# A change to a kernel

A Trainium2 kernel in raw Bass. Each change is traced through the code before it is run; then its result is given, and at the end why.

## The inputs

From the reference program:

~~~python
D_MODEL = 1024
BATCH = 1
SEQ = 256
DEPTH = 1
CONV_CH = D_MODEL // 2
CONV_K = 31
CONV_GROUPS = 8
POOL_CH = D_MODEL // 2
POOL_WINDOWS = (2, 4, 8, 16)
N_POOL_GROUPS = len(POOL_WINDOWS)
POOL_GROUP_CH = POOL_CH // N_POOL_GROUPS
POOL_GROUP_OUT = D_MODEL // N_POOL_GROUPS
N_BRANCH = 2
COL_A_VAL = CONV_CH
COL_A_GATE = 2 * CONV_CH
COL_POOL = 2 * CONV_CH + POOL_CH
COL_GATE_A = COL_POOL + D_MODEL
IN_COLS = COL_POOL + N_BRANCH * D_MODEL
D_FF = ((8 * D_MODEL // 3 + 127) // 128) * 128
FFN_K = 3
ALPHA = (2.0 * DEPTH) ** 0.25
BETA = (8.0 * DEPTH) ** -0.25
LN_EPS = 1e-5
N_MOD = 6
DEPTH_2 = 2
N_MIXERS = 3
GDN_DK = 128
GDN_DV = 128
GDN_HEADS = D_MODEL // GDN_DK
GDN_CONV = 4
GDN_CHUNK = 64
GDN_QK = GDN_HEADS * GDN_DK
GDN_V = GDN_HEADS * GDN_DV
GDN_IN = 2 * GDN_QK + 2 * GDN_V + 2 * GDN_HEADS
MOBA_DH = 128
MOBA_HEADS = D_MODEL // MOBA_DH
MOBA_BLOCK = 256
MOBA_TOPK = 3
MOBA_QBLOCK = 16
ROPE_THETA = 500000.0
ROPE_DIMS = MOBA_DH // 4
RET_DK = 256
def setup_inputs(seed=0):
    out = dict(first_inputs(seed))
    for name, value in second_inputs(seed + 1).items():
        if name != "x":
            out[name + "_2"] = value
    return out
def setup_inputs(seed=0):
    import zlib
    import numpy as np
    out = dict(_drawn_inputs(seed))
    spreads = {}
    factors = {'b_ada': 8.0,
     'b_dw_a': 8.0,
     'ln_a_g': 8.0,
     'ln_a_b': 49.013,
     'pool_scale': 8.0,
     'b_dw_f': 8.0,
     'a_norm_g_2': 22.712}
    for name, (base, spread) in spreads.items():
        noise = np.random.default_rng([zlib.crc32(name.encode()), seed]).standard_normal(out[name].shape)
        drawn = base * np.exp(spread * noise) if base else spread * noise
        out[name] = jnp.asarray(drawn.astype(out[name].dtype))
    for name, factor in factors.items():
        out[name] = (out[name] * factor).astype(out[name].dtype)
    return out
~~~

## The kernel

This version passes the check below. Parts that the changes do not touch are left out, as marked.

~~~python
from contextlib import ExitStack
import numpy as np
import concourse.bass as bass
from concourse import mybir
F = mybir.dt.float32
FR = mybir.dt.float32r
ALU = mybir.AluOpType
ACT = mybir.ActivationFunctionType
AX = mybir.AxisListType
P = 128
S = 256
D = 1024
NC = D // P
FF = 22
# ... lines 15 to 19 left out
RAW = 11
# ... lines 21 to 49 left out
ATT_BANK = {what: 4 + i % 4 for i, what in enumerate(ATT)}
ATT_OUT = {"tile": lambda n: ("qk_out", n), "s": lambda n: ("smax", (n, 1)), "t": lambda n: ("probT", n),
           "a": lambda n: ("att_lo", n)}
ATT_FREE = {what: ATT_OUT[ATT[i - 4][0]](ATT[i - 4][1]) for i, what in enumerate(ATT) if i > 3}
# ... lines 54 to 56 left out
def stream_plan():
# ... lines 58 to 81 left out
    for i, u in enumerate(w):
# ... lines 83 to 89 left out
PLAN = stream_plan()
UNITS = [u for u in PLAN if u[0] != "ada"]
UNIT = {u: j for j, u in enumerate(UNITS)}
PLACE = [i for i, u in enumerate(PLAN) if u[0] != "ada"]
# ... lines 94 to 107 left out
def delta_order(do):
# ... lines 109 to 170 left out
    tile(16, [step, then("state", 0)], [step])
    tile(17, [step, then("carry", 0)], [step, then("vturn", 1), then("vturn", 3)])
    tile(18, [step, then("solve", 2)], [step])
    tile(19, [then("qk", 0)], [then("solve", 1)])
    tile(20, [then("qsum", 0)], [then("state", 1), then("qk", 1)])
    tile(21, [then("o", 0)], [then("carry", 1), then("qsum", 1), then("gsq", 0)])
    tile(22, [then("o", 1), then("gsq", 1), then("gate", 0, 1)])
    tile(23, [then("qk", 2), then("solve", 3)], [then("gturn", 0), then("gturn", 1), then("qsum", 2)])
    do["last"]()
    do["gout"](0)
    do["qk"](3)
    do["o"](2)
    do["gout"](1)
    do["qsum"](3)
    do["gsq"](2)
    do["gate"](2)
    do["gout"](2)
    do["o"](3)
    do["gturn"](2)
    do["gsq"](3)
    do["gate"](3)
    do["gout"](3)
    do["gout"](4)
    do["gturn"](3)
    for k in range(5, 8):
        do["gout"](k)
SHARED = {"first_norm": ("xbn", "xmv", "xrs", "xstat", "xn_v", "xT_v"), "first_act": ("silu_c", "xsd", "xn_a", "xT_a"),
          "pool": ("win_sum", "win", "pool_edge", "pool_rest", "mean_pool", "pooled"),
          "softmax": ("smax", "sneg", "psum", "prob"), "rotary": ("rope", "roped"),
          "softplus": ("soft", "gg", "gcum", "nbeg", "sdec"),
          "rule_pe": ("kturn_mm", "kk", "turnT_mm", "P_mm", "T_mm", "TT_mm", "rv_mm", "vn_mm", "state_mm",
                      "carry_mm", "qss_mm", "qk", "o_mm", "gturn_mm"),
# ... lines 203 to 209 stand in the diff
class Marks:
    def __init__(self, make):
        self.make, self.sems, self.place, self.count, self.counting = make, {}, {}, {}, True
    def sem(self, name):
        name = SEM_OF.get(name, name)
        if name not in self.sems:
            self.sems[name] = self.make("s_" + name)
        return self.sems[name]
    def up(self, name, key=0):
        chain = SEM_OF.get(name, name)
        n = self.count[chain] = self.count.get(chain, 0) + 1
        if self.counting:
            assert (name, key) not in self.place, (name, key)
            self.place[name, key] = n
        assert self.place[name, key] == n, (name, key)
        return self.sem(name), 1
    def at(self, name, key=0):
        return self.sem(name), 1 if self.counting else self.place[name, key]
    def ready(self):
        self.count, self.counting = {}, False
class Waits:
    def __init__(self, g):
        self.g, self.passed = g, {}
    def wait_ge(self, sem, value):
        if self.passed.get(sem.name, 0) < value:
            self.passed[sem.name] = value
            self.g.wait_ge(sem, value)
class Counting:
    def wait_ge(self, sem, value):
        return self
    def then_inc(self, sem, value):
        return self
# ... lines 242 to 244 left out
    tensor_reduce = reciprocal = stream_shuffle = tensor_tensor_reduce = memset = dma_start = bn_stats = bn_aggr = matmul
def program(nc, wts, head, vecs, csts, rows, xtok, xT, low_dram, inv_dram, out):
    with ExitStack() as ctx:
# ... lines 248 to 274 left out
        sm = sb("sm", [P, 256])
# ... lines 276 to 278 left out
        bank = [ctx.enter_context(nc.psum_tensor(f"ps{i}", [P, 512], F)) for i in range(8)]
# ... lines 280 to 286 left out
        up, at = marks.up, marks.at
        raws = [sem(f"s_raw{i}") for i in range(RAW)]
        s_vec, s_cst, s_x, s_out, s_first = sem("s_vec"), sem("s_cst"), sem("s_x"), sem("s_out"), sem("s_first")
        s_rows_in = sem("s_rows_in")
# ... lines 291 to 313 left out
        def smv(o, n=2):
            return sm[:, o:o + 8 * n].rearrange("p (c n) -> p c n", c=n)
# ... lines 316 to 327 left out
        tm, tT, rv, vn = groups(B[0]), groups(B[1]), groups(h), groups(vb)
        og = tT
        lm = [Z[:, a:a + 1024].rearrange("p (c i s) -> p c i s", c=2, i=4) for a in (3072, 4096)]
        qsq = crow[:, :].rearrange("p (u i s) -> p u i s", u=2, i=2)
        kss, ks, qss, mo, ocf = (smv(o) for o in (176, 192, 208, 224, 240))
        blk_low, blk_inv = ev[:, 0, :], blk[:, 0, :]
        tm_blk = st[:, 0, :].rearrange("p (n j) -> p n j", n=16)
        blk_of = eps[:, 8:16]
        bm = [blk_low.rearrange("p (j i) -> p i j", j=16), blk_inv.rearrange("p (i j) -> p i j", i=16)]
        def blocks(v, lv, side):
            return v.rearrange("p i (b h m) -> p i b h m", h=2, m=1 << lv)[:, :, :, side, :]
        def two(t, u):
            q, i = u // 2, u % 2 * 2
            return t.rearrange("p (c q) i s -> p c q i s", c=2)[:, :, q, i:i + 2, :]
        def turned_out(nid, k):
            return bank[OUT_BANKS[nid][k // 2]][:, (k % 2) * S:(k % 2) * S + S]
        def tokens_by(v, c, q):
            return v[:, c, 4 * q:4 * q + 4].unsqueeze(2).to_broadcast([P, 4, P])
        def tile_bank(n):
            return 4 + n % 3 if n < 8 else n % 3
        def by_two(b):
            return bank[b][:, :].rearrange("p (c i s) -> p c i s", c=2, i=2)
        zt = B[5][:, :, :].rearrange("p a b -> p (a b)").rearrange("p (c n) -> p c n", c=2)
        ss = Z[:, 3072:4096].rearrange("p (g i s) -> p g i s", g=2, i=4)
        pm = ev[:, :, :].rearrange("p a b -> p (a b)").rearrange("p (g i s) -> p g i s", g=2, i=4)
        qq, kk_, sw = B[2], B[3], B[4]
        pr = B[0][:, :, :].rearrange("p a b -> p (a b)").rearrange("p (h s) -> p h s", h=8)
        p0 = B[1][:, 0:4, :].rearrange("p a b -> p (a b)").rearrange("p (h s) -> p h s", h=8)
        pT3 = B[4][:, :, :].rearrange("p a b -> p (a b)")[:, 0:1536].rearrange("p (h s) -> p h s", h=4)
        stat = smv(176, 8)
        vv = B[5][:, :, :].rearrange("p a b -> p (a b)").rearrange("p (c n) -> p c n", c=2)
        ofin = h[:, :, :].rearrange("p a b -> p (a b)").rearrange("p (c n) -> p c n", c=2)
        nt = B[0][:, :, :].rearrange("p a b -> p (a b)").rearrange("p (c n) -> p c n", c=2)
        half_ev = ev[:, :, :].rearrange("p a b -> p (a b)").rearrange("p (c n) -> p c n", c=2)
        row_gb = B[2][:, :, :].rearrange("p a b -> p (a b)").rearrange("p (r n) -> p r n", r=2)
        fst, fmv, frs, fnm = (sm[:, a:b].rearrange("p (c n) -> p c n", c=2) for a, b in ((0, 24), (24, 28), (28, 30), (30, 32)))
        mg, xs, ga, yb = B[1], B[2], B[4], B[5]
        xt = B[4][:, :, :].rearrange("p a b -> p (a b)").rearrange("p (c n) -> p c n", c=2)
        xh = B[5]
        yt = B[2][:, :, :].rearrange("p a b -> p (a b)").rearrange("p (c n) -> p c n", c=2)
        xst, xmv, xrs, xnm = sm[:, 0:24].rearrange("p (c n) -> p c n", c=2), sm[:, 24:28], sm[:, 28:30], sm[:, 30:31]
        POOL_BANKS = (6, 6, 7, 7, 5, 5, 6, 6)
        X1_V, H2_V = (0, 1), (0, 1, 4, 5)
        PE_TAPS = list(range(15, 31))
        TAPS_AT = {n: t for n, t in zip(range(1, 13), (1, 1, 1, 2, 2, 1, 2, 2, 1, 1, 1, 1))}
        def sync(g, s):
            g.dma_start(first[:, :], head).then_inc(s_first, 16)
            for c in range(2):
                g.dma_start(xt[:, c, :], xtok[c]).then_inc(s_xtok[c], 16)
            for i in range(len(PLAN)):
                if i == 32:
                    g.dma_start(vec[:, :], vecs).then_inc(s_vec, 16)
                elif i == 36:
                    g.dma_start(cst[:, :], csts).then_inc(s_cst, 16)
                elif i == 40:
                    g.dma_start(xa[:, :, :], xT).then_inc(s_x, 16)
                if i >= RAW:
                    kind, n = PLAN[i - RAW]
                    if kind == "ada":
                        s.wait_ge(*at("ada", n))
                    else:
                        s.wait_ge(*at("lo", UNIT[kind, n]))
                g.dma_start(raw[:, i % RAW, :], wts[i]).then_inc(raws[i % RAW], 16)
                if PLAN[i] == ("w131", 8):
                    s.wait_ge(*at("scores", 7))
                    g.dma_start(B[2][:, :, :].rearrange("p a b -> p (a b)"), rows).then_inc(s_rows_in, 16)
                if PLAN[i][0] == "gdn" and PLAN[i][1] in DELTA_AT:
                    what, q = DELTA_AT[PLAN[i][1]]
                    if what == "low":
                        s.wait_ge(*at("low", (0, q)))
                        s.wait_ge(*at("low", (1, q)))
                        for b in range(4):
                            d = slice(16 * b, 16 * b + 16)
                            g.dma_start(low_dram[q, :, b].rearrange("n i j -> i n j"),
                                        lm[q][d, :, :, d].rearrange("p c i s -> p (c i) s")).then_inc(s_low[q], 16)
                    elif what == "blk":
                        s.wait_ge(s_low[0], 128)
                        s.wait_ge(s_low[1], 128)
                        g.dma_start(blk_low, low_dram.rearrange("q n b i j -> (q n b) (i j)")).then_inc(s_blk, 16)
                    elif what == "inv":
                        s.wait_ge(*at("inv", 15))
                        g.dma_start(inv_dram.rearrange("q n b i j -> (q n b) (i j)"), blk_inv).then_inc(s_inv, 16)
                    else:
                        s.wait_ge(s_inv, 16)
# ... lines 412 to 418 stand in the diff
        def gpsimd(g, s):
            g.memset(idle[:, :].bitcast(F), 1.0).then_inc(*up("fill", "idle"))
            g.memset(ones[:, 0, :], 1.0 / 1024).then_inc(*up("fill", "1024"))
            g.memset(ones[:, 1, :], 1.0 / 512).then_inc(*up("fill", "512"))
            g.memset(ones[:, 2, :], 1.0).then_inc(*up("fill", "one"))
            g.memset(eps[:, 0:1], LN_EPS).then_inc(*up("fill", "eps"))
            g.memset(eps[:, 2:3], LN_EPS / ALPHA2 ** 2).then_inc(*up("fill", "eps_a"))
# ... lines 426 to 431 stand in the diff
                for _ in range(n):
                    g.matmul(bank[b][:, 0:S], idle[:, 0:P], idle[:, :], start=True, stop=True, skip_group_check=True)
            def three(o, wh, wl, xh, xl, first, last, flip=False):
                for n, (a, b) in enumerate(((wh, xh), (wh, xl), (wl, xh))):
                    l, r = (b, a) if flip else (a, b)
                    m = g.matmul(o, l, r, start=first and n == 0, stop=last and n == 2, skip_group_check=True)
                return m
            def tile(kind, n, b, h_of, free=None):
                j = UNIT[kind, n]
                wh, wl = slot(j)
                if free:
                    s.wait_ge(*free)
                s.wait_ge(*at("lo", j))
                for k in range(8):
                    if h_of in BY_TOKENS:
                        s.wait_ge(*at("hl", (h_of, part_of(k), 0)))
                        s.wait_ge(*at("hl", (h_of, part_of(k), 1)))
                    else:
                        s.wait_ge(*at("hl", (h_of, k)))
                    m = three(bank[b][:, 0:S], wh[:, k * P:k * P + P], wl[:, k * P:k * P + P], hh[:, k, :], hl[:, k, :],
                              k == 0, k == 7)
                m.then_inc(*up("unit", j))
            def first_tiles(units, banks, h_of, frees=()):
                for f in frees:
                    s.wait_ge(*f)
                for k in range(8):
                    s.wait_ge(*at("hl", (h_of, k)))
                    for (kind, n), b in zip(units, banks):
                        j = UNIT[kind, n]
                        wh, wl = slot(j)
                        s.wait_ge(*at("lo", j))
                        m = three(bank[b][:, 0:S], wh[:, k * P:k * P + P], wl[:, k * P:k * P + P], hh[:, k, :],
                                  hl[:, k, :], k == 0, k == 7)
                        if k == 7:
                            m.then_inc(*up("unit", j))
            def rows_in(kind, k, b0, xh, xl, made, first, last, frees=()):
                j = UNIT[kind, k]
                wh, wl = slot(j)
# ... lines 470 to 473 left out
                for n in range(8):
                    m = three(acc(b0, n), wh[:, n * P:n * P + P], wl[:, n * P:n * P + P], xh, xl, first and n % 2 == 0,
                              last)
                    if last and n in (1, 3, 5):
                        m.then_inc(*up("acc", (kind, n // 2)))
                m.then_inc(*up("unit", j))
# ... lines 480 to 520 left out
            for n in range(8):
                if n == 2:
                    j = UNIT["pool", 0]
                    wh, wl = slot(j)
                    s.wait_ge(*at("lo", j))
                    for i in range(8):
                        s.wait_ge(*(at("gate_a", (1, 3, 7)[i // 2]) if i < 6 else at("yb", 1)))
                        s.wait_ge(*at("pooled", i // 2))
                        m = three(acc(POOL_BANKS[i], i % 2), wh[:, i * P:i * P + P], wl[:, i * P:i * P + P], fh[:, i // 2, :],
                                  fl[:, i // 2, :], i % 2 == 0, True)
                        if i % 2:
                            m.then_inc(*(up("unit", j) if i == 7 else up("yb_mm", i)))
# ... lines 533 to 559 left out
                    s.wait_ge(*made(k))
                    for c in range(2):
                        m = g.transpose(bank[TOK_BANKS[nid][2 * c + k // 4]][:, (k % 4) * P:(k % 4) * P + P],
                                        xa[:, k, c * P:c * P + P], ident)
                    if k in (3, 7):
                        m.then_inc(*up("tok_in", (nid, k // 4)))
            def turn_out(nid):
                for half in range(2):
                    for c in range(2):
                        s.wait_ge(*at("norm_a" if half else "norm_v", (nid, c)))
                        for k in range(4 * half, 4 * half + 4):
                            m = g.transpose(turned_out(nid, k)[:, c * P:c * P + P], nt[:, c, k * P:k * P + P], ident)
                    m.then_inc(*up("turned", (nid, half)))
            turn_in("x1", lambda k: at("res", ("x1", k)))
            spin(14, 6)
            turn_out("x1")
            turn_in("h2", lambda k: at("n_v" if k in X1_V else "n_a", ("x1", k)))
            spin(12, 6)
            turn_out("h2")
            R3 = [4, 5, 6, 7]
            def carry_in(y, k, cs=(0, 1)):
                for c in cs:
                    if y in BY_TOKENS:
                        s.wait_ge(*at("n_v" if k < 4 else "n_a", (y, k, c)))
                    else:
                        s.wait_ge(*at("n_v" if k in H2_V else "n_a", (y, k)))
                    g.matmul(bank[2 * c + k // 4][:, (k % 4) * P:(k % 4) * P + P], xa[:, k, c * P:c * P + P], ident,
                             is_transpose=True, start=k % 4 == 0, stop=False, skip_group_check=True)
            def rows_out_of(kind, k, xh, xl, made, cs, last, between=None):
                j = UNIT[kind, k]
                wh, wl = slot(j)
                s.wait_ge(*at("lo", j))
                s.wait_ge(*made)
                for c in cs:
                    v = slice(c * P, c * P + P)
                    for n in range(2):
                        m = three(bank[2 * c + n][:, :], wh[:, n * 512:n * 512 + 512], wl[:, n * 512:n * 512 + 512],
# ... lines 597 to 602 stand in the diff
                    m.then_inc(*up("unit", j))
            def turn_tok(nid, c, frees, halves=(0, 1)):
                for half in halves:
                    s.wait_ge(*at("norm_a" if half else "norm_v", (nid, c)))
                    s.wait_ge(*frees[half])
                    for i in range(4):
                        k = 4 * half + i
                        m = g.transpose(bank[4 + 2 * c + half][:, i * P:i * P + P], nt[:, c, k * P:k * P + P], ident)
                    m.then_inc(*up("turned", (nid, c, half)))
            def tokens_unit(kind, nid, k, c):
                j = UNIT[kind, k]
                wh, wl = slot(j)
                v = slice(c * P, c * P + P)
                s.wait_ge(*at("lo", j))
                s.wait_ge(*at("hl", (nid, part_of(k), c)))
                for n in range(2):
                    m = three(bank[2 * c + n][:, :], wh[:, n * 512:n * 512 + 512], wl[:, n * 512:n * 512 + 512],
                              hh[:, k, v], hl[:, k, v], k == 0, k == 7, flip=True)
                if c:
                    m.then_inc(*up("unit", j))
                elif (kind, k) == ("vt", 7):
                    m.then_inc(*up("tok", kind))
            def absorb(kind, nid, frees):
                turn_tok(nid, 0, frees[0], (1,))
                for k in range(4):
                    tokens_unit(kind, nid, k, 0)
                    if k == 2:
                        turn_tok(nid, 1, frees[1])
                for k in range(4):
                    tokens_unit(kind, nid, k, 1)
            def ffn_tokens(kup, kdown, kr, nid, frees, between=None):
                def down(j, cs):
# ... lines 635 to 694 left out
            def z(k):
                j = UNIT["gz", k]
                wh, wl = slot(j)
# ... lines 698 to 700 left out
                for b in (2, 0, 1, 3):
                    c, n = b // 2, b % 2
                    m = three(bank[b][:, :], wh[:, n * 512:n * 512 + 512], wl[:, n * 512:n * 512 + 512],
# ... lines 704 to 706 left out
                m.then_inc(*up("unit", j))
# ... lines 708 to 728 left out
            def gdn_tile(n, half):
# ... lines 730 to 734 left out
                wh, wl = slot(j)
                s.wait_ge(*(at("z", n % 3) if n in (8, 9, 10) else at("conv4", n - 3)))
                s.wait_ge(*at("lo", j))
                for k in range(4 * half, 4 * half + 4):
                    m = three(bank[tile_bank(n)][:, 0:S], wh[:, k * P:k * P + P], wl[:, k * P:k * P + P], hh[:, k, :],
                              hl[:, k, :], k == 0, k == 7)
                if half:
                    m.then_inc(*up("unit", j))
# ... lines 743 to 850 left out
            delta_order({"z": z, "ba": ba, "soft": nothing, "gsum": gsum, "rows": rows, "decays": nothing, "tile": gdn_tile,
                         "kturn": kturn, "kk": kk, "inv": nothing, "fill": nothing, "turnT": turnT, "level_p": level_p,
                         "level_t": level_t, "vturn": vturn, "solve": solve, "state": state, "carry": carry,
                         "last": residual_in, "qk": qk, "o": o, "gsq": nothing, "gate": nothing, "gturn": gturn, "gout": gout,
# ... lines 855 to 937 left out
            ffn_tokens("w131", "w21", "w13r1", "x5", x5_free)
        def scalar(g, s):
            def high(j):
                if j < len(UNITS):
                    s.wait_ge(*landed(PLACE[j]))
                    if j >= SPLIT:
                        s.wait_ge(*at("unit", j - SPLIT))
# ... lines 945 to 993 left out
            for t in range(4):
                s.wait_ge(*(at("acc", ("ina", t)) if t < 3 else at("unit", UNIT["ina", 7])))
# ... lines 996 to 1001 left out
            for n in range(8):
                if n < 4:
                    s.wait_ge(*(at("acc", ("inb", 2)) if n < 2 else at("unit", UNIT["inb", 7])))
# ... lines 1005 to 1009 left out
                s.wait_ge(*at("unit", UNIT["in", 12 + n]))
                g.activation(ga[:, n, :], bank[[2, 3, 4, 5][n % 4]][:, 0:S], ACT.Sigmoid).then_inc(*up("gate_a", n))
            for n in range(8):
                if n == 2:
                    for i in range(8):
                        s.wait_ge(*(at("unit", UNIT["pool", 0]) if i > 5 else at("yb_mm", i + 1 - i % 2)))
# ... lines 1016 to 1022 left out
                s.wait_ge(*at("unit", UNIT["in", 20 + n]))
# ... lines 1024 to 1032 left out
            for c in range(2):
                s.wait_ge(*at("tmv", ("ya", c)))
                g.activation(frs[:, c, :], fmv[:, c, 1:2], ACT.Sqrt, bias=eps[:, 0:1]).then_inc(*up("tsd", ("ya", c)))
            table(ACT.Silu)
            s.wait_ge(*at("tnm", ("ya", 1)))
            g.activation(yt[:, 1, 0:512], bank[1][:, :], ACT.Identity, scale=frs[:, 1, :],
                         bias=fnm[:, 1, :]).then_inc(*up("norm_a", ("ya", 1)))
            s.wait_ge(*at("turned", ("ya", 1)))
            for k in range(4):
                g.activation(cv[:, k, :], acc(6, k), ACT.Silu, scale=V("ln_a_g", k), bias=V("ln_a_b", k)).then_inc(*up("silu_y", k))
                s.wait_ge(*at("unit", UNIT["in", 27]))
# ... lines 1044 to 1057 left out
            def normed(nid):
                for c in range(2):
                    s.wait_ge(*at("tmv", (nid, c)))
                g.activation(frs, fmv[:, :, 1:2], ACT.Sqrt, bias=eps[:, 0:1]).then_inc(*up("tsd", nid))
                s.wait_ge(*at("tnm", nid))
                for c in range(2):
                    g.activation(nt[:, c, 512:1024], bank[TOK_BANKS[nid][2 * c + 1]][:, :], ACT.Identity, scale=frs[:, c, :],
                                 bias=fnm[:, c, :]).then_inc(*up("norm_a", (nid, c)))
# ... lines 1066 to 1088 left out
            def ffn(kup, kdown, conv):
                for j in range(FF):
                    for half in (0, 1):
# ... lines 1092 to 1094 left out
                        s.wait_ge(*at("unit", UNIT[kup, n]))
# ... lines 1096 to 1108 left out
                    if j >= 4:
                        s.wait_ge(*at("unit", UNIT[kdown, j - 4]))
# ... lines 1111 to 1116 left out
            def norm_tokens(nid, gain, bias, j):
                def deviation(c):
                    s.wait_ge(*at("tmv", (nid, c)))
                    g.activation(frs[:, c, :], fmv[:, c, 1:2], ACT.Sqrt, bias=eps[:, 2:3]).then_inc(*up("tsd", (nid, c)))
                def normed(c):
                    s.wait_ge(*at("tnm", (nid, c)))
                    g.activation(nt[:, c, 512:1024], bank[2 * c + 1][:, :], ACT.Identity, scale=frs[:, c, :],
                                 bias=fnm[:, c, :]).then_inc(*up("norm_a", (nid, c)))
# ... lines 1125 to 1150 left out
            def ffn_tokens(kup, kdown, kr):
                for k in range(8):
                    high(UNIT[kr, k] + AHEAD)
                s.wait_ge(*at("unit", UNIT[kr, 7]))
                for c in range(2):
                    g.activation(half_ev[:, c, :], bank[2 * c][:, :], ACT.Silu).then_inc(*up("f4_gate", (kup, c)))
                for j in range(4, FF):
                    for half in (0, 1):
# ... lines 1159 to 1164 left out
                        s.wait_ge(*at("unit", UNIT[kup, n]))
# ... lines 1166 to 1173 left out
                    s.wait_ge(*at("unit", UNIT[kdown, j - 4]))
# ... lines 1175 to 1187 left out
            def zsilu():
                for b in (2, 0, 1, 3):
                    s.wait_ge(*(at("z_mm", b) if b != 3 else at("unit", UNIT["gz", 7])))
                    g.activation(zt[:, b // 2, b % 2 * 512:b % 2 * 512 + 512], bank[b][:, :],
                                 ACT.Silu).then_inc(*up("z", b))
            def soft(i):
                if i == 0:
# ... lines 1195 to 1197 left out
                    g.activation(sm[:, 80:88], V("a_log", 0, 8), ACT.Exp).then_inc(*up("softe", 1))
# ... lines 1199 to 1228 left out
            def gdn_tile(n, half):
# ... lines 1230 to 1235 left out
                s.wait_ge(*at("unit", UNIT["gdn", t]))
# ... lines 1237 to 1317 left out
            def gturn(u):
# ... lines 1319 to 1321 left out
                if u == 2:
                    s.wait_ge(*at("unit", UNIT["gdn", DELTA_TILES[-1]]))
# ... lines 1324 to 1330 left out
            delta_order({"z": nothing, "ba": nothing, "soft": soft, "gsum": nothing, "rows": rows, "decays": decays,
                         "tile": gdn_tile, "kturn": kturn, "kk": kk, "inv": nothing, "fill": fill, "turnT": turnT,
                         "level_p": level_p, "level_t": level_t, "vturn": vturn, "solve": one_bank, "state": state,
                         "carry": one_bank, "last": lambda: silu(23), "qk": qk, "o": o, "gsq": gsq, "gate": gate,
# ... lines 1335 to 1358 left out
            def apply(hd):
                b = ATT_BANK["a", hd]
                s.wait_ge(*at("applied", hd))
                if hd == 0:
                    s.wait_ge(*at("unit", UNIT["vt", 7]))
                g.activation(hh[:, hd, :], bank[b][:, 0:S], ACT.Copy).then_inc(*up("att_hi", hd))
            for n in range(16):
                high(UNIT["qkv", n] + AHEAD)
                s.wait_ge(*at("unit", UNIT["qkv", n]))
# ... lines 1368 to 1383 left out
            s.wait_ge(*at("tok", "vt"))
# ... lines 1385 to 1400 left out
            ffn_tokens("w131", "w21", "w13r1")
            table(ACT.Sqrt)
            for c in range(2):
                s.wait_ge(*at("fmv", c))
                g.activation(frs[:, c, :], fmv[:, c, 1:2], ACT.Sqrt, bias=eps[:, 2:3]).then_inc(*up("fsd", c))
                s.wait_ge(*at("fnm", c))
                g.activation(ofin[:, c, 512:1024], bank[2 * c + 1][:, :], ACT.Identity, scale=frs[:, c, :],
                             bias=fnm[:, c, :]).then_inc(*up("fa", c))
        def vector(g, s):
            def ada(i):
# ... lines 1411 to 1416 left out
                g.tensor_tensor_reduce(r, r, crow[:, :], 1.0, 0.0, ALU.mult, ALU.add,
                                       mod[:, col:col + 1]).then_inc(*up("ada", n))
                if n < 16 or n % 8 == 7:
# ... lines 1420 to 1422 left out
                    g.scalar_tensor_tensor(out=m, in0=m, scalar=1.0 if name[:2] == "sc" else 0.0,
                                           in1=b_ada[:, a:col + 1], op0=ALU.add, op1=ALU.add).then_inc(*up("mod", key))
# ... lines 1425 to 1432 left out
            def residual_gated(nid, b0, kind, gate, name, n_xs):
                s.wait_ge(*at("mod", name))
                for n in range(8):
                    s.wait_ge(*at("xs", (n_xs, n)))
                    s.wait_ge(*(at("unit", UNIT[kind]) if n > 5 else at("acc", (kind[0], n // 2))))
                    g.scalar_tensor_tensor(out=xa[:, n, :], in0=acc(b0, n), scalar=gate(n), in1=xs[:, n, :], op0=ALU.mult,
                                           op1=ALU.add).then_inc(*up("res", (nid, n)))
            for c in range(2):
                s.wait_ge(*xtok_in[c])
                for i in range(2):
                    g.bn_stats(xst[:, c, 6 * i:6 * i + 6], xt[:, c, 512 * i:512 * i + 512]).then_inc(*up("xbn", (c, i)))
                s.wait_ge(*at("xbn", (c, 1)))
                g.bn_aggr(xmv[:, 2 * c:2 * c + 2], xst[:, c, :].rearrange("p (i n) -> p i n", i=2)).then_inc(*up("xmv", c))
# ... lines 1446 to 1481 left out
            def tap(i):
                for t in range(4):
                    w, src = V("w_dw_a", t * 31 + i), ypad[:, t, 2 + i:2 + i + S]
                    if i == 0:
                        s.wait_ge(*at("ya", t))
                        g.tensor_scalar(cv[:, t, :], src, w, V("b_dw_a", t), ALU.mult, ALU.add).then_inc(*up("tap", (i, t)))
                    else:
                        s.wait_ge(*at("tap", (i - 1, t)))
                        g.scalar_tensor_tensor(out=cv[:, t, :], in0=src, scalar=w, in1=cv[:, t, :], op0=ALU.mult,
                                               op1=ALU.add).then_inc(*up("tap", (i, t)))
            def window(lev):
# ... lines 1493 to 1498 left out
                g.tensor_tensor(dst[:, lev:4, sh:272], src[:, lev:4, sh:272], src[:, lev:4, 0:272 - sh],
                                ALU.add).then_inc(*up("win_sum", lev))
# ... lines 1501 to 1543 left out
            for c in range(2):
                s.wait_ge(*at("ya_tok", c))
                g.bn_stats(fst[:, c, 0:6], bank[c][:, :]).then_inc(*up("tbn", ("ya", c)))
                s.wait_ge(*at("tbn", ("ya", c)))
                g.bn_aggr(fmv[:, c, :], fst[:, c, 0:6].rearrange("p (i n) -> p i n", i=1)).then_inc(*up("tmv", ("ya", c)))
            for c in range(2):
                s.wait_ge(*at("tsd", ("ya", c)))
                g.reciprocal(frs[:, c, :], frs[:, c, :]).then_inc(*up("trs", ("ya", c)))
                s.wait_ge(*at("trs", ("ya", c)))
                if c == 0:
                    g.tensor_scalar(yt[:, 0, 0:512], bank[0][:, :], fmv[:, 0, 0:1], frs[:, 0, :], ALU.subtract,
                                    ALU.mult).then_inc(*up("norm_v", ("ya", 0)))
                else:
                    g.scalar_tensor_tensor(out=fnm[:, 1, :], in0=fmv[:, 1, 0:1], scalar=-1.0, in1=frs[:, 1, :], op0=ALU.mult,
# ... lines 1558 to 1571 left out
            for n in range(8):
                s.wait_ge(*(at("unit", UNIT["pw", 3]) if n > 5 else at("acc", ("pw", n // 2))))
# ... lines 1574 to 1576 left out
                g.tensor_tensor(mg[:, n, :], mg[:, n, :], yb[:, n, :], ALU.add).then_inc(*up("merged", n))
# ... lines 1578 to 1584 left out
            def normed(nid):
                for n in range(2):
                    for c in range(2):
                        s.wait_ge(*at("tok_in", (nid, n)))
                        g.bn_stats(fst[:, c, 6 * n:6 * n + 6], bank[TOK_BANKS[nid][2 * c + n]][:, :]).then_inc(*up("tbn", (nid, c, n)))
                for c in range(2):
                    s.wait_ge(*at("tbn", (nid, c, 1)))
                    g.bn_aggr(fmv[:, c, :], fst[:, c, :].rearrange("p (i n) -> p i n", i=2)).then_inc(*up("tmv", (nid, c)))
                s.wait_ge(*at("tsd", nid))
                g.reciprocal(frs, frs).then_inc(*up("trs", nid))
                s.wait_ge(*at("trs", nid))
                g.scalar_tensor_tensor(out=fnm, in0=fmv[:, :, 0:1], scalar=-1.0, in1=frs, op0=ALU.mult,
                                       op1=ALU.mult).then_inc(*up("tnm", nid))
                for c in range(2):
                    g.tensor_scalar(nt[:, c, 0:512], bank[TOK_BANKS[nid][2 * c]][:, :], fmv[:, c, 0:1], frs[:, c, :], ALU.subtract,
                                    ALU.mult).then_inc(*up("norm_v", (nid, c)))
            def turned_affine(nid, k, gain, bias, o):
                s.wait_ge(*at("turned", (nid, k // 4)))
                g.tensor_scalar(o[:, k, :], turned_out(nid, k), gain(k), bias(k), ALU.mult, ALU.add).then_inc(*up("n_v", (nid, k)))
# ... lines 1604 to 1625 left out
            def ffn(kup, kdown, conv):
                for j in range(FF):
                    for half in (0, 1):
# ... lines 1629 to 1631 left out
                        if conv:
                            s.wait_ge(*at("tap2", t))
                            g.scalar_tensor_tensor(out=e[:, 1:], in0=p[:, 0:S - 1], scalar=V("w_dw_f", n * 3 + 1),
                                                   in1=e[:, 1:], op0=ALU.mult, op1=ALU.add).then_inc(*up("tap1", t))
                            s.wait_ge(*at("tap1", t))
                            g.scalar_tensor_tensor(out=e[:, 2:], in0=p[:, 0:S - 2], scalar=V("w_dw_f", n * 3),
                                                   in1=e[:, 2:], op0=ALU.mult, op1=ALU.add).then_inc(*up("ff_conv", (kup, t)))
# ... lines 1639 to 1650 left out
            def norm_tokens(nid, kind, gain, bias, j):
                def stats(c):
                    s.wait_ge(*(at("unit", UNIT[kind]) if c else at("tok", kind[0])))
                    for n in range(2):
                        g.bn_stats(fst[:, c, 6 * n:6 * n + 6], bank[2 * c + n][:, :]).then_inc(*up("tbn", (nid, c, n)))
                    s.wait_ge(*at("tbn", (nid, c, 1)))
                    g.bn_aggr(fmv[:, c, :], fst[:, c, :].rearrange("p (i n) -> p i n", i=2)).then_inc(*up("tmv", (nid, c)))
                def normed(c):
                    s.wait_ge(*at("tsd", (nid, c)))
                    g.reciprocal(frs[:, c, :], frs[:, c, :]).then_inc(*up("trs", (nid, c)))
                    s.wait_ge(*at("trs", (nid, c)))
                    g.scalar_tensor_tensor(out=fnm[:, c, :], in0=fmv[:, c, 0:1], scalar=-1.0, in1=frs[:, c, :], op0=ALU.mult,
                                           op1=ALU.mult).then_inc(*up("tnm", (nid, c)))
                    g.tensor_scalar(nt[:, c, 0:512], bank[2 * c][:, :], fmv[:, c, 0:1], frs[:, c, :], ALU.subtract,
                                    ALU.mult).then_inc(*up("norm_v", (nid, c)))
                def affine(c, k):
                    s.wait_ge(*at("turned", (nid, c, 0)))
                    g.tensor_scalar(xa[:, k, c * P:c * P + P], bank[4 + 2 * c][:, k * P:k * P + P], gain(k), bias(k), ALU.mult,
                                    ALU.add).then_inc(*up("n_v", (nid, k, c)))
# ... lines 1670 to 1699 left out
            def ffn_tokens(kup, kdown, kr):
                for k in range(8):
                    low(UNIT[kr, k] + AHEAD)
                for c in range(2):
                    s.wait_ge(*at("f4_gate", (kup, c)))
                    s.wait_ge(*at("unit", UNIT[kr, 7]))
# ... lines 1706 to 1735 left out
            def soft(i):
                if i == 0:
                    g.tensor_reduce(blk_of, ident.rearrange("p (b j) -> p b j", b=8), AX.X, ALU.add).then_inc(*up("block_of"))
                    s.wait_ge(*at("beta"))
                    g.tensor_tensor(ax, pba[:, :, 8:16], V("dt", 0, 8).unsqueeze(1).to_broadcast([P, 2, 8]),
                                    ALU.add).then_inc(*up("soft", 0))
# ... lines 1742 to 1744 left out
                    g.scalar_tensor_tensor(out=ex, in0=rl, scalar=-2.0, in1=ax, op0=ALU.mult,
                                           op1=ALU.add).then_inc(*up("soft", 2))
                else:
                    s.wait_ge(*at("softe", 2))
                    g.tensor_tensor(ex, ex, rl, ALU.add).then_inc(*up("soft", 3))
                    s.wait_ge(*at("soft", 3))
                    g.scalar_tensor_tensor(out=gg, in0=ex, scalar=-1.0,
                                           in1=sm[:, 80:88].unsqueeze(1).to_broadcast([P, 2, 8]), op0=ALU.mult,
# ... lines 1753 to 1789 left out
            def last():
                convolve(23)
                low(UNIT["gdn", DELTA_TILES[23]] + AHEAD)
            def convolve(n):
# ... lines 1794 to 1796 left out
                for i in (2, 1, 0):
                    d = 3 - i
                    m = g.scalar_tensor_tensor(out=dst[:, d:], in0=bank[b][:, 0:S - d], scalar=V("a_conv", t * 4 + i),
                                               in1=dst[:, d:], op0=ALU.mult, op1=ALU.add)
# ... lines 1801 to 1803 left out
            def kturn(q):
                take_bank()
                take_bank()
                for c in range(2):
                    s.wait_ge(*at("ksq", (c, q)))
                    g.tensor_reduce(kss[:, c, 4 * q:4 * q + 4], rv[:, 2 * c + q], AX.X, ALU.add).then_inc(*up("kss", (c, q)))
                if q:
                    s.wait_ge(*at("kss", (1, 1)))
                    g.tensor_scalar(ks, kss, NORM_EPS, None, ALU.add).then_inc(*up("ks", 0))
# ... lines 1813 to 1876 left out
            def carry(q):
# ... lines 1878 to 1881 left out
                for i in range(4):
                    hd = 4 * q + i
                    m = g.scalar_tensor_tensor(out=rv[:, 2 + q, i, :], in0=bank[b][:, i * P:i * P + P],
                                               scalar=nbeg[:, 1, hd:hd + 1], in1=rv[:, 2 + q, i, :], op0=ALU.mult,
                                               op1=ALU.add)
# ... lines 1887 to 1895 left out
            def qsum(u):
                b, hs = take_bank() if u == 3 else 3, slice(2 * u, 2 * u + 2)
                s.wait_ge(*at("qss_mm", u))
                g.tensor_scalar(qss[:, :, hs], bank[b][:, 0:4].rearrange("p (c n) -> p c n", c=2), P * NORM_EPS,
                                P * NORM_EPS * NORM_EPS, ALU.mult, ALU.add).then_inc(*up("qss", u))
# ... lines 1901 to 1903 left out
            def gsq(u):
                hs = slice(2 * u, 2 * u + 2)
                s.wait_ge(*at("osq", u))
                g.tensor_reduce(mo[:, :, hs], two(tm, u), AX.X, ALU.add).then_inc(*up("oss", u))
                s.wait_ge(*at("oss", u))
                s.wait_ge(*at("qss", u))
                g.scalar_tensor_tensor(out=mo[:, :, hs], in0=mo[:, :, hs], scalar=1.0 / P, in1=qss[:, :, hs], op0=ALU.mult,
                                       op1=ALU.add).then_inc(*up("orms", u))
# ... lines 1912 to 1936 left out
            delta_order({"z": nothing, "ba": nothing, "soft": soft, "gsum": nothing, "rows": rows, "decays": nothing,
                         "tile": gdn_tile, "kturn": kturn, "kk": kk, "inv": inv, "fill": nothing, "turnT": turnT,
                         "level_p": level_p, "level_t": level_t, "vturn": one_bank, "solve": solve, "state": one_bank,
                         "carry": carry, "last": last, "qk": qk, "o": o, "gsq": gsq, "gate": gate, "gturn": gturn, "gout": gout,
# ... lines 1941 to 1946 left out
            def rope(dst, n):
# ... lines 1948 to 1955 left out
                g.tensor_tensor(x, x, y, ALU.add).then_inc(*up("roped", i))
            def scores(hd):
                b, x = ATT_BANK["s", hd], stat[:, hd, :]
                s.wait_ge(*at("scores", hd))
                g.tensor_tensor_reduce(p0[:, hd, :], bank[b][:, 0:P], C("caus"), 1.0, -3e38, ALU.add, ALU.max,
                                       x[:, 0:1]).then_inc(*up("smax", (hd, 0)))
                g.tensor_tensor_reduce(pr[:, hd, :], bank[b][:, P:3 * P], C("caus0", 0, 256), 1.0, -3e38, ALU.add,
# ... lines 1963 to 1981 left out
                if n in (2, 4, 6, 8):
                    rope(qq, n - 2)
                if n == 10:
                    rope(kk_, 0)
                if n in (12, 14):
                    scores(n - 12)
                    scores(n - 11)
            rope(kk_, 6)
            low(UNIT["vt", 4] + AHEAD)
            scores(4)
            scores(5)
            weights(0)
            weights(1)
            low(UNIT["vt", 5] + AHEAD)
            scores(6)
            scores(7)
            weights(2)
            weights(3)
            low(UNIT["vt", 6] + AHEAD)
            for hd in (4, 5, 6, 7):
                weights(hd)
            s.wait_ge(*at("unit", UNIT["vt", 7]))
            for b in (2, 3):
                g.tensor_scalar(vv[:, 1, (b - 2) * 512:(b - 2) * 512 + 512], bank[b][:, :], 1.0 / ALPHA2, None,
                                ALU.mult).then_inc(*up("v_v", b))
            low(UNIT["vt", 7] + AHEAD)
            apply(0)
            apply(1)
            for k in range(6):
                low(UNIT["bout", k] + AHEAD)
                apply(k + 2)
            norm_tokens("x5", ("bout", 7), veccol("ln1_g_2", 1), veccol("ln1_b_2", 1), UNIT["w13r1", 2])
# ... lines 2014 to 2021 stand in the diff
                s.wait_ge(*at("fmv", c))
                v = ofin[:, c, 0:512]
                g.scalar_tensor_tensor(out=v, in0=bank[2 * c][:, :], scalar=fmv[:, c, 0:1], in1=row_gb[:, 0, 0:512],
                                       op0=ALU.subtract, op1=ALU.mult).then_inc(*up("fcent", c))
                s.wait_ge(*at("fsd", c))
                g.reciprocal(frs[:, c, :], frs[:, c, :]).then_inc(*up("frs", c))
                s.wait_ge(*at("frs", c))
                g.scalar_tensor_tensor(out=fnm[:, c, :], in0=fmv[:, c, 0:1], scalar=-1.0, in1=frs[:, c, :], op0=ALU.mult,
# ... lines 2030 to 2040 stand in the diff
        block = ctx.enter_context(nc.Block())
        @block.sync
        def _(g):
            sync(g, Waits(g))
        @block.gpsimd
        def _(g):
            gpsimd(g, Waits(g))
        @block.scalar
        def _(g):
            scalar(g, Waits(g))
        @block.tensor
        def _(g):
            tensor(g, Waits(g))
        @block.vector
        def _(g):
            vector(g, Waits(g))
ADA = [1, 0, 2, 4, 3, 5]
def _constants():
    i = np.arange(P)
    tri = (i[:, None] <= i[None, :]).astype(np.float32)
    caus = np.where(i[None, :] <= i[:, None], 0.0, NEG).astype(np.float32)
    lev = []
    for n in range(4, 7):
        m = 1 << n
        same = (i[:, None] // (2 * m)) == (i[None, :] // (2 * m))
        lev.append((same & ((i[:, None] // m) % 2 == 1) & ((i[None, :] // m) % 2 == 0)).astype(np.float32))
    freq = np.power(np.float32(500000.0), -np.arange(16, dtype=np.float32) / np.float32(16)).astype(np.float32)
    ang = np.arange(S, dtype=np.float32)[None, :] * freq[:, None]
    cos = np.zeros((P, S), np.float32)
    sin = np.zeros((P, S), np.float32)
    cos[0:16] = cos[16:32] = np.cos(ang)
    sin[0:16] = -np.sin(ang)
    sin[16:32] = np.sin(ang)
    cnt = np.concatenate([1.0 / np.minimum(np.arange(16) + 1, w) for w in (2, 4, 8, 16)]).astype(np.float32)
    parts = {"tri": tri, "caus0": np.zeros_like(caus), "caus": caus, "tcaus": np.ascontiguousarray(caus.T),
             "lev": np.concatenate(lev, axis=1), "eye16": np.broadcast_to(np.eye(16, dtype=np.float32).reshape(1, 256), (P, 256)), "cos": cos, "sin": sin,
             "icnt": np.broadcast_to(cnt, (P, 64))}
    return np.ascontiguousarray(np.concatenate([parts[n] for n, _ in CST], axis=1))
def _cols(a):
    return np.asarray(a).reshape(-1, P).T
def _vectors(x):
    taps = lambda w: np.asarray(w).reshape(w.shape[0], -1, P).transpose(2, 1, 0).reshape(P, -1)
    w_in = np.asarray(x["a_w_in_2"])[0]
    parts = {
# ... lines 2085 to 2094 left out
    return np.ascontiguousarray(np.concatenate([parts[n] for n, _ in VEC], axis=1))
# ... lines 2096 to 2100 left out
def _weights(x):
# ... lines 2102 to 2104 left out
    units = {
# ... lines 2106 to 2115 left out
        "w131": _nmaj(g["f_w13_2"][1]), "w21": g["f_w2_2"][1].reshape(FF, P, 1024),
# ... lines 2117 to 2120 left out
def kernel(**inputs):
# ... lines 2122 to 2135 left out
    aps = {k: nc.dram_tensor(k, a.shape, F, kind="ExternalInput").ap() for k, a in arrays.items()}
    out = nc.dram_tensor("out", (1, S, D), F, kind="ExternalOutput").ap()
    between = [nc.dram_tensor(f"between{i}", (2, 8, 8, 16, 16), F, kind="Internal").ap() for i in range(2)]
# ... lines 2139 to 2141 left out
~~~

## The check

Each version is built for the chip and then run in the instruction-level simulator with its race detector on. The run must end, and the outputs must be finite and agree with the reference within bounds. A version can fail by a data race, a semaphore race, a deadlock, NaN or inf, wrong values, a read of memory that it has not written, or a refusal by the build. The simulator fills memory that was never written with NaN and refuses most reads of bytes that still belong to an earlier tile.

## Change 1, to the kernel above

~~~diff
--- before.py
+++ after.py
@@ -203,7 +203,7 @@
           "rule_act": ("ksq", "kd", "klen", "turnT", "rv", "state", "qsq", "osq", "osd", "gh"),
           "rule_dve": ("kss", "ks", "low", "inv", "T", "TT", "P", "wd", "vn", "r1", "qss", "qdec", "attn", "oss", "orms", "ocf",
                        "gated", "gl"), "merge": ("gated_a", "merged", "merged_lo"),
-          "last_norm": ("fbn", "fmv", "fcent", "frs", "fnm", "fgain", "out_tok"), "last_act": ("fsd", "fa"),
+          "last_norm": ("fbn", "fmv", "fcent", "frs", "fnm", "fgain", "out_tok"), "last_pool": ("pgain", "out_pool"), "last_act": ("fsd", "fa"),
           "tok_norm": ("tbn", "tmv", "trs", "tnm", "norm_v"), "tok_act": ("tsd", "norm_a"), "f4_act": ("f4_gate", "f4_hi"),
           "f4_dve": ("f4", "f4_lo")}
 SEM_OF = {e: name for name, events in SHARED.items() for e in events}
@@ -412,7 +412,7 @@
                         g.dma_start(tm_blk, inv_dram.rearrange("q n b i j -> (b i) (q n) j")).then_inc(s_tm, 16)
             for c in range(2):
                 for n in range(2):
-                    s.wait_ge(*at("out_tok", (c, n)))
+                    s.wait_ge(*(at("out_tok", (c, n)) if c or not n else at("out_pool")))
                     v = slice(512 * n, 512 * n + 512)
                     g.dma_start(out[c, :, v], ofin[:, c, v]).then_inc(s_out, 16)
             s.wait_ge(s_out, 64)
@@ -426,6 +426,12 @@
             g.memset(eps[:, 1:2], NORM_EPS).then_inc(*up("fill", "eps2"))
             g.memset(ypad[:, :, 0:32], 0.0).then_inc(*up("fill", "pad"))
             g.memset(up_pad[:, :, 0:16], 0.0).then_inc(*up("fill", "pool"))
+            v = ofin[:, 0, 512:1024]
+            s.wait_ge(s_rows_in, 16)
+            s.wait_ge(*at("fa", 0))
+            g.tensor_tensor(v, v, row_gb[:, 0, 512:1024], ALU.mult).then_inc(*up("pgain"))
+            s.wait_ge(*at("pgain"))
+            g.tensor_tensor(v, v, row_gb[:, 1, 512:1024], ALU.add).then_inc(*up("out_pool"))
         def tensor(g, s):
             def spin(n, b=7):
                 s.wait_ge(*at("fill", "pad"))
@@ -597,6 +603,8 @@
                                   xh[:, v], xl[:, v], False, last, flip=True)
                         if between and n == 0:
                             between()
+                        if last and kind == "w21" and n == 0:
+                            m.then_inc(*up("last_mm", c))
                     if last:
                         m.then_inc(*(up("unit", j) if c else up("tok", kind)))
                 if 1 in cs and not last:
@@ -2014,8 +2022,8 @@
             ffn_tokens("w131", "w21", "w13r1")
             s.wait_ge(s_rows_in, 16)
             for c in range(2):
-                s.wait_ge(*(at("unit", UNIT["w21", FF - 1]) if c else at("tok", "w21")))
                 for n in range(2):
+                    s.wait_ge(*(at("last_mm", c) if n == 0 else at("unit", UNIT["w21", FF - 1]) if c else at("tok", "w21")))
                     g.bn_stats(fst[:, c, 6 * n:6 * n + 6], bank[2 * c + n][:, :]).then_inc(*up("fbn", (c, n)))
                 s.wait_ge(*at("fbn", (c, 1)))
                 g.bn_aggr(fmv[:, c, :], fst[:, c, :].rearrange("p (i n) -> p i n", i=2)).then_inc(*up("fmv", c))
@@ -2030,11 +2038,11 @@
                                        op1=ALU.mult).then_inc(*up("fnm", c))
                 g.scalar_tensor_tensor(out=v, in0=v, scalar=frs[:, c, :], in1=row_gb[:, 1, 0:512], op0=ALU.mult,
                                        op1=ALU.add).then_inc(*up("out_tok", (c, 0)))
-                v = ofin[:, c, 512:1024]
-                s.wait_ge(*at("fa", c))
-                g.tensor_tensor(v, v, row_gb[:, 0, 512:1024], ALU.mult).then_inc(*up("fgain", c))
-                s.wait_ge(*at("fgain", c))
-                g.tensor_tensor(v, v, row_gb[:, 1, 512:1024], ALU.add).then_inc(*up("out_tok", (c, 1)))
+            v = ofin[:, 1, 512:1024]
+            s.wait_ge(*at("fa", 1))
+            g.tensor_tensor(v, v, row_gb[:, 0, 512:1024], ALU.mult).then_inc(*up("fgain", 1))
+            s.wait_ge(*at("fgain", 1))
+            g.tensor_tensor(v, v, row_gb[:, 1, 512:1024], ALU.add).then_inc(*up("out_tok", (1, 1)))
         for engine in (sync, gpsimd, scalar, tensor, vector):
             engine(Counting(), Counting())
         marks.ready()
~~~

### Trace

1. Hunks in order.
 - `SHARED` gains chain `last_pool` with events `pgain`, `out_pool`: one new semaphore.
 - `sync`: the wait for the output DMA of (c=0, n=1) moves from `out_tok (0,1)` to `out_pool`.
 - `gpsimd`: after the memsets, waits on `s_rows_in` and `fa 0`, then two `tensor_tensor` instructions on `ofin[:, 0, 512:1024]` and `row_gb`.
 - `rows_out_of`: on the last call for `w21`, the third matmul of n=0 raises `last_mm` c, another new semaphore.
 - `vector`: statistics of half n=0 wait on `last_mm`, of half n=1 on `tok`/`unit`.
 - `vector`: gain and bias of the high half stay only for c=1 and move behind the loop.

2. Do the counts of `last_pool` agree? `up("pgain")` uses key 0 and gets 1; `up("out_pool")` gets 2. `at("pgain")` gives 1 and `at("out_pool")` gives 2. Only gpsimd raises the chain, so the value 2 can be met only by both instructions being done. In the counting pass `sync` runs first, but `at` returns 1 there without a lookup, so no missing key arises.

3. What value does `s.wait_ge(*at("fa", 0))` get? `last_act` is raised by scalar alone: fsd 0, fa 0, fsd 1, fa 1, giving 1 to 4. The wait is for 2, which is the write of `ofin[:, 0, 512:1024]` by the Identity activation. Could fsd 1 supply the 2? Increments ride on engine instructions and the scalar queue is strict FIFO, with fsd 1 third. The value 2 means fa 0 finished.

4. Sync conditions: (0,0) gives `c or not n` = True, so `out_tok (0,0)`; (0,1) gives 0 or False, so `out_pool`; (1,0) and (1,1) give `out_tok`. The removed `out_tok (0,1)` has no other printed waiter. Four DMAs still add 64 to `s_out`, matching `s.wait_ge(s_out, 64)`.

5. `last_norm` after the change: fbn(0,0)=1, fbn(0,1)=2, fmv0=3, fcent0=4, frs0=5, fnm0=6, out_tok(0,0)=7, fbn(1,0)=8, fbn(1,1)=9, fmv1=10, fcent1=11, frs1=12, fnm1=13, out_tok(1,0)=14, fgain1=15, out_tok(1,1)=16. All come from vector in emission order, and both passes run the same code, so the assert in `up` holds. The wait on `fgain` 1 uses the key that is raised.

6. The gpsimd operands: does every byte have a writer? `ofin` is a view of `h`, and its upper c=0 half is written by fa 0, which is awaited. `row_gb` is a view of `B[2]`, loaded by `g.dma_start(B[2]..., rows)` with +16 on `s_rows_in`; `s.wait_ge(s_rows_in, 16)` stands before the read, and 16 is the full DMA increment. Both operands are SBUF, and the result is SBUF, so the PSUM ban on GpSimd is not touched. The shapes are [128, 512] for all. The same views served a vector `tensor_tensor`, and the Trainium skill's GPSIMD Engine Reference lists elementwise `tensor_tensor` as an ordinary instruction of this engine.

7. Two consecutive Pool instructions in place: does the add see the product? That page warns that consecutive Pool instructions are no barrier between cores. Here each core reads only its own partitions, and `s.wait_ge(*at("pgain"))` stands between them anyway. The earlier memsets write `idle`, `ones`, `eps`, `ypad` and `up_pad`, none of them these views by the printed names. The gpsimd stream carries nothing after the addition, and its fills precede the new waits, so parking on `fa 0` holds nobody up.

8. Is the n=0 increment placed on a complete sum? `three` returns its third matmul; for n=0 that is the last write to bank 2c in the call whose `last` is true. Matmuls complete in program order, so earlier units into bank 2c are finished too. `between()` is called in front of the new `then_inc`, yet `m` still names the n=0 matmul, since `between` cannot rebind a local of `rows_out_of`. The n=1 matmul is a different object and takes `unit` or `tok`, so no instruction gets two increments here.

9. Could `("last_mm", c)` be raised twice, tripping the assert? In the same last block, c=0 raises `up("tok", kind)`, also asserted unique, and c=1 raises `unit` j, likewise unique. The new event occurs once per c in the same branch. The order across c sets the counts: `down` is left out, but with c=0 first `last_mm 0` is 1 and `last_mm 1` is 2. If c=1 were first, counts would still follow emission order on one in-order engine.

10. PSUM collisions from the earlier statistics. Vector `bn_stats` of bank 0 after `last_mm 0` overlaps matmuls into bank 1; c=1 uses bank 2 while PE writes bank 3. PE leaves c=0 banks before or beside c=1, always in other banks. The bn_stats for n=1 still waits on `tok w21` (bank 1) or `unit` (bank 3). Thus no bank is shared in time.

11. The block removed from the loop held vector at `fa 0` before c=1. What was protected? fa 0 reads bank 1, `frs[:,0]`, `fnm[:,0]`. Vector at c=1 writes `fst[:,1]`, `fmv[:,1]`, `frs[:,1]`, `fnm[:,1]`, `ofin[:,1,0:512]` and reads banks 2 and 3: disjoint from fa 0. Scalar fa 1 reads bank 3 after `fnm` 1 (13), past vector's `bn_stats` at 9; the vector's following instruction touches only SBUF. Scalar's fsd 1 writes `frs[:,1]` after fmv1, and vector's reciprocal waits `fsd` 1.

12. Writes to `ofin`: pool (0, high), vector (0, low), (1, low), (1, high after `fa` 1), scalar (c, high). The first vector write, fcent0, still follows `tok w21`, because the n=1 statistics precede it. Distinct columns, so no overlap with gpsimd. Vector and gpsimd may contend for the shared SBUF port pair, which costs time only.

13. Is there a cycle? gpsimd waits on scalar fa 0; that waits on fnm 0; that waits on fsd 0 and fmv 0; those wait on PE. PE's printed lines wait on nothing new. Sync waits on out_pool after all weight DMAs have been issued, so the rows DMA is already out. No loop.

14. Semaphores: two more. The total cannot be formed from printed lines; of the 256 on the core some are reserved, and names are grouped into chains, which leaves a small unseen risk.

15. Weighing: the arithmetic is unchanged, gain then bias on the same columns. The riskiest new access is the gpsimd read of `ofin[:, 0, 512:1024]`, closed by `s.wait_ge(*at("fa", 0))` at value 2; next is the early read of bank 2c, closed by the increment on its final matmul. The forecast is a pass.

Verdict before the run: it passes the check (chance of passing: 91 in 100).

### Result

The version passed the check. It also gave the right result on a Trainium2 chip.

## Why change 1 passed

A near version failed with a data race:

~~~text
PsumBankConflict: PSUM bank conflict (core 0): DVE READ(ps1) and the earlier PE WRITE(ps1) both use PSUM bank 1, partitions 0-31, and nothing orders them: the earlier instruction is PE instruction #7219 and engine DVE is only synchronized with PE instructions through #7216.
Prior Instruction I-10941 :  PE Matmult out=[dt.float32@ps1_set+256:[[512, 128], [1, 256]]] in=[dt.float32r@lo_set+768:[[5120, 128], [1, 256]], dt.float32r@fh_set+256:[[1024, 128], [1, 128]]] start_tensor_calc=False stop_tensor_calc=True tile_size=(128, 128) tile_position=(0, 0)  update:S[s_tok]++1
[cut]
~~~

From that version to this one (the hunks that bear on the fault; one other is left out):

~~~diff
--- before.py
+++ after.py
@@ -600,12 +599,11 @@
                 for c in cs:
                     v = slice(c * P, c * P + P)
-                    parts = ((0, 512), (512, 512)) if not last or kind != "w21" else ((0, 512), (512, 256), (768, 256))
-                    for n, (a, w) in enumerate(parts):
-                        m = three(bank[2 * c + a // 512][:, a % 512:a % 512 + w], wh[:, a:a + w], wl[:, a:a + w],
+                    for n in range(2):
+                        m = three(bank[2 * c + n][:, :], wh[:, n * 512:n * 512 + 512], wl[:, n * 512:n * 512 + 512],
                                   xh[:, v], xl[:, v], False, last, flip=True)
                         if between and n == 0:
                             between()
-                        if last and kind == "w21" and n < 2:
-                            m.then_inc(*up("last_mm", (c, n)))
+                        if last and kind == "w21" and n == 0:
+                            m.then_inc(*up("last_mm", c))
                     if last:
                         m.then_inc(*(up("unit", j) if c else up("tok", kind)))
@@ -2025,12 +2023,9 @@
             s.wait_ge(s_rows_in, 16)
             for c in range(2):
-                s.wait_ge(*at("last_mm", (c, 0)))
                 for n in range(2):
-                    g.bn_stats(lst[:, c, 6 * n:6 * n + 6], bank[2 * c][:, n * S:n * S + S]).then_inc(*up("fbn", (c, n)))
-                for n in range(2, 4):
-                    s.wait_ge(*(at("last_mm", (c, 1)) if n < 3 else at("unit", UNIT["w21", FF - 1]) if c else at("tok", "w21")))
-                    g.bn_stats(lst[:, c, 6 * n:6 * n + 6], bank[2 * c + 1][:, n % 2 * S:n % 2 * S + S]).then_inc(*up("fbn", (c, n)))
-                s.wait_ge(*at("fbn", (c, 3)))
-                g.bn_aggr(fmv[:, c, :], lst[:, c, :].rearrange("p (i n) -> p i n", i=4)).then_inc(*up("fmv", c))
+                    s.wait_ge(*(at("last_mm", c) if n == 0 else at("unit", UNIT["w21", FF - 1]) if c else at("tok", "w21")))
+                    g.bn_stats(fst[:, c, 6 * n:6 * n + 6], bank[2 * c + n][:, :]).then_inc(*up("fbn", (c, n)))
+                s.wait_ge(*at("fbn", (c, 1)))
+                g.bn_aggr(fmv[:, c, :], fst[:, c, :].rearrange("p (i n) -> p i n", i=2)).then_inc(*up("fmv", c))
                 s.wait_ge(*at("fmv", c))
                 v = ofin[:, c, 0:512]
~~~

The easiest place to break is the early start of the final statistics. Vector now reads a PSUM bank while TensorE still works on the same token half, so the two must never share a bank. Here `last_mm` c rises on the third matmul of n=0, the last write to `bank[2 * c]`. The other read, of `bank[2 * c + 1]`, still waits on `tok` or `unit`, raised by the last matmul of n=1. The overlap is therefore bank 0 against bank 1, or bank 2 against bank 3.

The near version cut the upper half into `(512, 256), (768, 256)`, both in bank 1 for c=0. It let `bn_stats` for n=2 read bank 1 after `last_mm (0, 1)`, while the three matmuls of the last part were still unordered. The message fits: the prior write is at `ps1_set+256`, updates `s_tok`, and is #7219, while DVE is synchronized only through #7216, three earlier. The columns differed, but the PSUM page makes the bank and quadrant the unit, not the address.

The other new access, Pool's in-place gain and bias on `ofin[:, 0, 512:1024]`, is held by `s_rows_in` at 16, `fa` 0 and the wait on `pgain`. `sync` then waits on `out_pool`.

The trace in hindsight. The forecast was right. Steps 8 and 10 decided it: the increment sits on the last write to bank 2c, and the read of bank 2c+1 still waits for `tok` or `unit`. Steps 3, 6 and 7 close the Pool accesses, and the recounts hold: `fa` 0 is 2, `out_pool` is 2, `last_norm` ends at 16. Step 9 leaned on `down`, which is left out, and step 14 on a semaphore total that cannot be formed; the pass shows that the build accepted the total and that the omitted order of calls did no harm.

To carry over. When a reader of PSUM is released earlier by a finer increment, check that the increment follows the producer's last write to that whole bank and quadrant, not just to the columns read.
